# Two transformer layers: windowed sink attention, differential attention, gated feed-forward blocks

A Trainium2 kernel in Tile, and a series of changes to it. Each change is traced through the code, then its result is given.

The kernel carries six tiles of 128 rows, forming sequences of two and four tiles, through two attention mixers and two feed-forward blocks. Operands of the large products are split into high and low F32R parts, and each product is three matmuls into PSUM banks taken from one tag with eight slots. Weights arrive by `load` into a few raw slots, are split by ScalarE and VectorE into rings of five `whi` and `wlo` tiles, and are freed as the products consume them. Between blocks the residual rows `x` are stored in DRAM tiles `x_at[sub + 1][t]` and loaded again. Tile derives the semaphores from the recorded reads and writes, and a slot passes on only after every access to its earlier tile.

## The inputs

The reference program's inputs, by name, type and shape:

~~~text
x_prompt: float32 [1, 256, 1024]
x_sample: float32 [1, 512, 1024]
norm_mix_pre: float32 [2, 1024]
norm_mix_post: float32 [2, 1024]
norm_ffn_pre: float32 [2, 1024]
norm_ffn_post: float32 [2, 1024]
a_w_in: float32 [1, 1024, 1536]
a_w_o: float32 [1, 1024, 1024]
a_sinks: float32 [1, 16]
b_w_in: float32 [1, 1024, 3072]
b_w_o: float32 [1, 1024, 1024]
b_lambda_q1: float32 [1, 64]
b_lambda_k1: float32 [1, 64]
b_lambda_q2: float32 [1, 64]
b_lambda_k2: float32 [1, 64]
b_subln: float32 [1, 128]
ffn_w_gate_up: float32 [2, 1024, 5632]
ffn_w_down: float32 [2, 2816, 1024]
~~~

## The kernel

This version passes the check below. Parts that the changes do not touch are left out, as marked.

~~~python
import math
from contextlib import ExitStack
import concourse.bass as bass
import concourse.tile as tile
from concourse import mybir
from concourse._compat import with_exitstack
from concourse.masks import make_identity
F32 = mybir.dt.float32
F32R = mybir.dt.float32r
BF16 = mybir.dt.bfloat16
AF = mybir.ActivationFunctionType
ALU = mybir.AluOpType
AX = mybir.AxisListType
PSUM = bass.MemoryType.PSUM
P = 128
D = 1024
KT = D // P
HD = 64
DFF = 2816
NCH = DFF // P
NPAIR = NCH // 2
DOWN = ("b11", "t1", "t2", "b22", "t3", "t4")
RING = 5
NGRP = (NPAIR + 1) // 2
RAW = {"w": 2, "y": 2, "tt": 2, "rb": 2}
AHEAD = 4
TAIL = 3
SEQS = ((0, 2), (2, 4))
NT = 6
HALF = 384
EPS = 1e-6
MASK = -3.0e38
LAMBDA_INIT = 0.8 - 0.6 * math.exp(-0.3)
def seq_of(t):
    for first, n in SEQS:
        if first <= t < first + n:
            return first, n
    raise ValueError(t)
# ... lines 39 to 58 left out
):
    nc = tc.nc
    const = ctx.enter_context(tc.tile_pool(name="const", bufs=1))
    dram = ctx.enter_context(tc.tile_pool(name="dram", bufs=1, space=bass.MemoryType.DRAM))
    xpool = ctx.enter_context(tc.tile_pool(name="xpool", bufs=2))
    wpool = ctx.enter_context(tc.tile_pool(name="wpool", bufs=6))
    gpool = ctx.enter_context(tc.tile_pool(name="gpool", bufs=1))
    hpool = ctx.enter_context(tc.tile_pool(name="hpool", bufs=1))
    scr = ctx.enter_context(tc.tile_pool(name="scr", bufs=3))
    small = ctx.enter_context(tc.tile_pool(name="small", bufs=8))
    ps = ctx.enter_context(tc.tile_pool(name="ps", bufs=8, space=PSUM))
    def bank(name):
        return ps.tile([P, 512], F32, tag="ps", name=name)
    ident = const.tile([P, P], F32, name="ident")
    make_identity(nc, ident)
    ident_r = const.tile([P, P], F32R, name="ident_r")
    nc.vector.tensor_copy(out=ident_r, in_=ident)
    ident_b = const.tile([P, P], BF16, name="ident_b")
    nc.vector.tensor_copy(out=ident_b, in_=ident)
    masks = []
    for name, step, mult in (("mask_l", 1, -1), ("mask_r", -1, 1)):
        m = const.tile([P, P], BF16, name=name)
# ... lines 81 to 86 left out
    cos_sb = const.tile([P, 4, HD], F32, name="cos_sb")
    sin_sb = const.tile([P, 4, HD], F32, name="sin_sb")
    mhalf = const.tile([P, 8], F32, name="mhalf")
    nc.vector.memset(mhalf, -0.5)
    eps_sb = const.tile([P, 2], F32, name="eps_sb")
    nc.vector.memset(eps_sb[:, 0:1], EPS)
    nc.vector.memset(eps_sb[:, 1:2], P * EPS)
    sink = const.tile([P, 16], F32, name="sink")
    nsink = const.tile([P, 16], F32, name="nsink")
    subl = const.tile([P, 1], F32, name="subl")
    nlam = const.tile([P, 1], F32, name="nlam")
    def small_inputs():
# ... lines 99 to 102 left out
        lam_in = const.tile([P, 4, HD], F32, name="lam_in")
        nc.sync.dma_start(out=lam_in, in_=lams.partition_broadcast(P))
        lam_parts.append(lam_in)
    lam_parts = []
    def small_tables():
# ... lines 108 to 110 left out
        lprod = const.tile([P, 2, HD], F32, name="lprod")
        nc.vector.tensor_tensor(out=lprod, in0=lam_in[:, 0:2, :], in1=lam_in[:, 2:4, :], op=ALU.mult)
        lsum = const.tile([P, 2], F32, name="lsum")
        nc.vector.tensor_reduce(out=lsum, in_=lprod, axis=AX.X, op=ALU.add)
        lexp = const.tile([P, 2], F32, name="lexp")
        nc.scalar.activation(out=lexp, in_=lsum, func=AF.Exp)
        nc.vector.scalar_tensor_tensor(
            out=nlam, in0=lexp[:, 1:2], scalar=-LAMBDA_INIT, in1=lexp[:, 0:1],
            op0=ALU.add, op1=ALU.subtract,
        )
    raw_src, units = [], []
    def plain(src, n):
        units.append(("plain", len(raw_src), n))
        raw_src.append((src, n, "w"))
    for gi in range(4):
        for i in range(4):
            plain(wa[gi, i], 768)
    for n2 in range(2):
        for i in range(4):
# ... lines 130 to 157 left out
    raws, parts, b22s = {}, {}, {}
    state = {"dma": 0, "split": 0, "used": 0, "w": 0, "y": 0, "tt": 0, "rb": 0}
    tpool, dpool = [None], [None]
    quarters = {"tt": [], "rb": []}
    def load(dst, src):
        with ExitStack() as after:
            if dpool[0] is not None:
                after.enter_context(tc.issue_after(state["load"].ins))
            state["load"] = nc.sync.dma_start(out=dst, in_=src)
    def fetch(upto=None):
        while state["dma"] < (len(raw_src) if upto is None else upto):
            i = state["dma"]
            src, n, home = raw_src[i]
            if upto is None and (state[home] >= RAW[home] or home in quarters and dpool[0] is None):
                break
            if RAW["w"] <= i < 4:
                raw = first.tile([P, 768], F32, name=f"wraw{i}")
            elif home == "y":
                raw = new_y(f"wraw{i}")
            elif home in quarters:
                small_one = n < 1024
                raw = dpool[0].tile(
                    [P, n], F32, tag=home + "s" * small_one, name=f"{home}{i}", bufs=1 if small_one else NPAIR // 2)
            else:
                raw = wpool.tile([P, 1024], F32, tag="wraw", name=f"wraw{i}", bufs=RAW["w"])
            if not RAW["w"] <= i < 4:
                state[home] += 1
            load(raw[:, :n], src)
            raws[i] = raw
            state["dma"] += 1
    def two_parts(hi, lo, src):
        state["raw_hi"] = nc.scalar.copy(out=hi, in_=src)
        state["raw_lo"] = nc.vector.tensor_tensor(out=lo, in0=src, in1=hi.bitcast(F32), op=ALU.subtract)
    def prepare(upto):
        while state["split"] < min(upto, len(units)):
# ... lines 193 to 196 left out
            hi = wpool.tile([P, 1024], F32R, tag="whi", name=f"whi{i}", bufs=RING)
            lo = wpool.tile([P, 1024], F32R, tag="wlo", name=f"wlo{i}", bufs=RING)
# ... lines 199 to 202 left out
            elif kind in DOWN:
                raw = raws[r][:, :n] if kind != "t4" else None
                if kind in ("b11", "t1"):
# ... lines 206 to 208 left out
                    state[home] -= 1
                tt = quarters["tt"][0] if kind not in ("b11", "b22") else None
                rb = quarters["rb"][0] if kind in ("b22", "t3") else None
                if kind in ("t1", "t2"):
                    nc.vector.tensor_tensor(out=tt, in0=raw, in1=tt, op=ALU.subtract)
                src = {"b11": raw, "b22": raw, "t3": rb}.get(kind, tt)
            else:
                g, u = (raws[j] for j in r)
                b11, b21, b12, b22 = g[:, :512], g[:, 512:], u[:, :512], u[:, 512:]
                both = xpool.tile([P, 1024], F32R, tag="x", name=f"b22{i}")
                b22s[i] = both[:, :512], both[:, 512:]
                two_parts(*b22s[i], b22)
                nc.vector.tensor_tensor(out=b11, in0=b12, in1=b11, op=ALU.subtract)
                nc.vector.tensor_tensor(out=b12, in0=b12, in1=b22, op=ALU.subtract)
                nc.vector.tensor_tensor(out=b22, in0=b22, in1=b11, op=ALU.subtract)
                nc.vector.tensor_tensor(out=b21, in0=b21, in1=b22, op=ALU.subtract)
                src = u
            with ExitStack() as after:
# ... lines 227 to 251 left out
    def take(n):
        i = state["used"]
        state["used"] += n
        prepare(i + n)
        return [parts.pop(j) for j in range(i, i + n)]
    def free(n_live):
        prepare(state["used"] - n_live + RING)
    def split(hi, lo, src):
        state["hi"] = nc.scalar.copy(out=hi, in_=src)
        state["lo"] = nc.vector.tensor_tensor(out=lo, in0=src, in1=hi.bitcast(F32), op=ALU.subtract)
    def product_steps(out, pairs, start=True, stop=True, more=False):
        last = len(pairs) - 1
        def step(i):
            (ah, al), (bh, bl) = pairs[i]
            nc.tensor.matmul(out, ah, bh, start=start and i == 0, stop=False, skip_group_check=more)
            nc.tensor.matmul(out, ah, bl, start=False, stop=False, skip_group_check=more)
            nc.tensor.matmul(out, al, bh, start=False, stop=stop and i == last, skip_group_check=more)
        return [lambda i=i: step(i) for i in range(len(pairs))]
    def products(out, pairs, start=True, stop=True, more=False):
        for s in product_steps(out, pairs, start, stop, more):
            s()
# ... lines 273 to 281 left out
    def weave(a, b):
        na, nb = len(a), len(b)
        ia = ib = 0
        while ia < na or ib < nb:
# ... lines 286 to 288 left out
            else:
                b[ib]()
                ib += 1
    def placed(a, at, b):
        out = []
        for i in range(len(b) + 1):
            out += [s for s, k in zip(a, at) if k == i] + b[i:i + 1]
        return out
    def rstd(ss, eps, name):
        w = ss.shape[1]
        r = small.tile([P, 8], F32, tag="rstd", name=f"rstd_{name}")
        state["rstd"] = nc.scalar.activation(out=r[:, :w], in_=ss, func=AF.Identity, bias=eps)
        nc.gpsimd.tensor_tensor(out=r[:, :w], in0=r[:, :w], in1=mhalf[:, :w], op=ALU.pow)
        return r[:, :w]
    def row_rstd(src, junk, name):
        ss = small.tile([P, 1], F32, tag="ss", name=f"ss_{name}")
        nc.scalar.activation(out=junk, in_=src, func=AF.Square, scale=D ** -0.5, accum_out=ss)
        return rstd(ss, eps_sb[:, 0:1], name)
    def scaled(y, src, r, g):
        state["scaled"] = nc.vector.scalar_tensor_tensor(out=y, in0=src, scalar=r, in1=g, op0=ALU.mult, op1=ALU.mult)
    def new_y(name):
        return scr.tile([P, D], F32, tag="y", name=f"y_{name}")
    def gain(src, tag, name):
        g = gpool.tile([P, D], F32, tag=tag, name=f"{tag}{name}")
        nc.sync.dma_start(out=g, in_=src.partition_broadcast(P))
        return g
    h_hi = [hpool.tile([P, KT, HALF], F32R, name=f"hhi{i}") for i in range(2)]
    h_lo = [hpool.tile([P, KT, HALF], F32R, name=f"hlo{i}") for i in range(2)]
    def htile(t, k):
        half, at = t // 3, (t % 3) * P
        return h_hi[half][:, k, at:at + P], h_lo[half][:, k, at:at + P]
    x_in = [xp[t * P:(t + 1) * P, :] if t < 2 else xs[(t - 2) * P:(t - 1) * P, :] for t in range(NT)]
    x_out = [yp[t * P:(t + 1) * P, :] if t < 2 else ys[(t - 2) * P:(t - 1) * P, :] for t in range(NT)]
    x_at = [x_in]
    for i in range(3):
        x_at.append([dram.tile([P, D], F32, name=f"xd{i}_{t}") for t in range(NT)])
    x_at.append(x_out)
    def load_x(sub, t):
        x = xpool.tile([P, D], F32, tag="x", name=f"x{sub}_{t}")
        nc.sync.dma_start(out=x, in_=x_at[sub][t])
        return x
    def transposes(src, t, name, scale=None):
        half, at = t // 3, (t % 3) * P
        def step(b):
            tp = bank(f"tp_{name}_{b}")
            for j in range(4):
                k = 4 * b + j
                nc.tensor.transpose(tp[:, j * P:(j + 1) * P], src[:, k * P:(k + 1) * P], ident)
            v = tp.rearrange("p (k n) -> p k n", k=4)
            h4 = h_hi[half][:, 4 * b:4 * b + 4, at:at + P]
            l4 = h_lo[half][:, 4 * b:4 * b + 4, at:at + P]
            if scale is None:
                split(h4, l4, v)
            else:
                nc.scalar.activation(out=h4, in_=v, func=AF.Copy, scale=scale)
                nc.vector.scalar_tensor_tensor(
                    out=l4, in0=v, scalar=scale, in1=h4.bitcast(F32), op0=ALU.mult, op1=ALU.subtract)
        return [lambda: step(0), lambda: step(1)]
    def combine(src, t, name, comb, o):
        at = (t % 3) * P
        def turn(b):
            tp = bank(f"tp_{name}_{b}")
            for j in range(4):
                k = 4 * b + j
                nc.tensor.transpose(tp[:, j * P:(j + 1) * P], src[:, k * P:(k + 1) * P], ident)
            return tp
        v4 = lambda v: v.rearrange("p (k n) -> p k n", k=4)
        into = lambda half, b: tuple(v[half][:, 4 * b:4 * b + 4, at:at + P] for v in (h_hi, h_lo))
        if t < 3:
            for b in range(2):
                tp = turn(b)
                split(*into(0, b), v4(tp))
                nc.scalar.copy(out=o[t][:, b * 512:(b + 1) * 512], in_=tp)
            return
        a11, a12 = o[t - 3][:, :512], o[t - 3][:, 512:]
        s1, a22, s3, s2 = o[t][:, :512], o[t][:, 512:], src[:, :512], src[:, 512:]
        tp1, tp0 = turn(1), turn(0)
        nc.scalar.copy(out=a22, in_=tp1)
        split(*into(1, 1), v4(tp1))
        nc.vector.tensor_tensor(out=s1, in0=tp0, in1=a22, op=ALU.add)
        nc.vector.tensor_tensor(out=s3, in0=tp0, in1=a11, op=ALU.subtract)
        nc.vector.tensor_tensor(out=s2, in0=s1, in1=a11, op=ALU.subtract)
        split(*(v[:, :, at:at + P] for v in comb["s2"]), v4(s2))
        split(*into(1, 0), v4(s3))
        split(*(v[:, :, at:at + P] for v in comb["s1"]), v4(s1))
        nc.vector.tensor_tensor(out=a12, in0=a12, in1=s2, op=ALU.subtract)
        split(*(v[:, :, at:at + P] for v in comb["s4"]), v4(a12))
    def finish(sub, t, o, ssy, x, g, comb):
        r = {}
        m, (ss, y) = o[t], ssy
        def stage_a():
            with tc.high_priority():
                r[0] = rstd(ss[:, 1:2], ss[:, 0:1], f"post{sub}_{t}")
        def stage_b():
            with tc.high_priority():
                state["add"] = nc.vector.scalar_tensor_tensor(
                    out=x, in0=m, scalar=r[0], in1=x, op0=ALU.mult, op1=ALU.add)
                if g is not None:
                    r[1] = row_rstd(x, y, f"pre{sub + 1}_{t}")
            nc.sync.dma_start(out=x_at[sub + 1][t], in_=x)
        def stage_c():
            with tc.high_priority():
                scaled(y, x, r[1], g)
        def stage_d():
            if comb is not None:
                combine(y, t, f"h{sub + 1}_{t}", comb, o)
                return
            for s in transposes(y, t, f"h{sub + 1}_{t}"):
                s()
        return [stage_a, stage_b] + ([stage_c, stage_d] if g is not None else [])
    def last_tile(sub, t, m, ssy, x, r):
        halves = [slice(0, 512), slice(512, 1024)]
        for c, q in zip(halves, (nc.sync, nc.scalar)):
            nc.vector.scalar_tensor_tensor(
                out=x[:, c], in0=m[:, c], scalar=r, in1=x[:, c], op0=ALU.mult, op1=ALU.add)
            q.dma_start(out=x_at[sub + 1][t][:, c], in_=x[:, c])
    def staged(sub, units, o, sq, g, comb=None):
        st = []
        for i, t in enumerate((0, 3, 1, 2, 4, 5) if comb is not None else range(NT)):
            x = load_x(sub, t)
            units[t][0]()
            if i >= 2 and g is not None:
                st[i - 2][2]()
            if i >= 1:
                st[i - 1][1]()
            units[t][1]()
            if i >= 2 and g is not None:
                st[i - 2][3]()
            if g is None and t == NT - 1:
                last_tile(sub, t, o[t], sq[t], x, sq["last"])
                break
            st.append(finish(sub, t, o, sq[t], x, g, comb))
            st[i][0]()
        if g is None:
            return []
        return [st[NT - 2][2], st[NT - 1][1], st[NT - 2][3], st[NT - 1][2], st[NT - 1][3]]
    def rope(ap, dst, src, n, t, name):
        pos = t - seq_of(t)[0]
        t1 = ap.tile([P, n, HD], F32, tag="rope1", name=f"r1_{name}", bufs=1)
        t2 = ap.tile([P, n, HD], F32, tag="rope2", name=f"r2_{name}", bufs=1)
        h = HD // 2
        nc.vector.tensor_tensor(
            out=t1[:, :n], in0=src, in1=cos_sb[:, pos:pos + 1, :].broadcast_to([P, n, HD]), op=ALU.mult)
        nc.vector.tensor_tensor(
            out=t2[:, :n, :h], in0=src[:, :, h:], in1=sin_sb[:, pos:pos + 1, :h].broadcast_to([P, n, h]), op=ALU.mult)
        nc.vector.tensor_tensor(
            out=t2[:, :n, h:], in0=src[:, :, :h], in1=sin_sb[:, pos:pos + 1, h:].broadcast_to([P, n, h]), op=ALU.mult)
        nc.vector.tensor_tensor(out=dst, in0=t1[:, :n], in1=t2[:, :n], op=ALU.add)
    def column_blocks(taken, width):
        return [tuple(w[:, j * width:(j + 1) * width] for w in s) for s in taken for j in range(2)]
    def out_unit(t, wk, o, n2, gp, sq, name):
        pm = bank(name)
        steps = product_steps(pm, [(htile(t, k), wk[k]) for k in range(KT)])
        if t == NT - 1:
            steps = releasing(steps, 4)
        return steps + [lambda: project_end(t, pm, o, n2, gp, sq, name)]
    def project_end(t, pm, o, n2, gp, sq, name):
            if n2 == 0:
                ss, junk = small.tile([P, 2], F32, tag="sso", name=f"ss_{name}"), o[t][:, 512:]
# ... lines 448 to 457 left out
    def mixer_a(gp, g_next, first_steps, o):
        with ExitStack() as st:
            ap = st.enter_context(tc.tile_pool(name="apool", bufs=1, side="right", reuse_waits="tile"))
            kh, kl, vv, q, wk = {}, {}, {}, {}, {}
            pending = {}
            def unit(i):
                gi, t = divmod(i, NT)
                first, n = seq_of(t)
                if t == 0:
                    wk[gi] = column_blocks(take(4), HALF)
                elif t in (2, 4):
                    free(6 - t // 2)
                pm = bank(f"pqa_{i}")
                steps = product_steps(pm[:, :HALF], [(htile(t, k), wk[gi][k]) for k in range(KT)])
                if t == NT - 1:
                    steps = releasing(steps, 4, 2)
                def end():
                    if t == first:
                        vv[gi, first] = ap.tile([P, n, HD], F32, tag=f"v{first}", name=f"va{gi}_{first}", bufs=2)
                    nc.scalar.copy(out=vv[gi, first][:, t - first], in_=pm[:, 320:384])
                    qk = ap.tile([P, 5, HD], F32, tag="qk", name=f"qk{i}", bufs=2)
                    rope(ap, qk, pm[:, :320].rearrange("p (n d) -> p n d", d=HD), 5, t, f"a{i}")
                    sp = ap.tile([P, 6, 2, HD], F32R, tag="sp", name=f"sp{i}", bufs=2)
                    nc.scalar.copy(out=sp[:, 0:4, 0], in_=qk[:, 0:4])
                    nc.scalar.copy(out=sp[:, 4], in_=qk[:, 4:5].broadcast_to([P, 2, HD]))
                    nc.vector.tensor_tensor(
                        out=sp[:, 0:4, 1], in0=qk[:, 0:4], in1=sp.bitcast(F32)[:, 0:4, 0], op=ALU.subtract)
                    nc.vector.tensor_tensor(
                        out=sp[:, 5], in0=qk[:, 4:5].broadcast_to([P, 2, HD]), in1=sp.bitcast(F32)[:, 4], op=ALU.subtract)
                    def turn():
                        if t == first:
                            kh[gi, first] = ap.tile([P, n * P], F32R, tag=f"kh{first}", name=f"kha{gi}_{first}")
                            kl[gi, first] = ap.tile([P, n * P], F32R, tag=f"kl{first}", name=f"kla{gi}_{first}")
                        q[i] = ap.tile([P, 4, P], F32R, tag="q", name=f"qa{i}", bufs=4)
                        tq, tk = ps.tile([P, 512], F32R, tag="ps", name=f"tqa{i}"), ps.tile([P, 512], F32R, tag="ps", name=f"tka{i}")
                        at = slice((t - first) * P, (t - first + 1) * P)
                        for j in range(2):
                            nc.tensor.transpose(tk[:, j * P:(j + 1) * P], sp[:, 4 + j].rearrange("p a d -> p (a d)"), ident_r)
                        for j in range(4):
                            nc.tensor.transpose(tq[:, j * P:(j + 1) * P], sp[:, j].rearrange("p a d -> p (a d)"), ident_r)
                        nc.scalar.copy(out=kh[gi, first][:, at], in_=tk.bitcast(F32)[:, 0:P])
                        nc.scalar.copy(out=kl[gi, first][:, at], in_=tk.bitcast(F32)[:, P:2 * P])
                        nc.scalar.copy(out=q[i].rearrange("p h n -> p (h n)"), in_=tq.bitcast(F32))
                    pending[i] = turn
                return steps + [end]
            blocks = {}
            def score(i, j):
                gi, t = divmod(i, NT)
                first, n = seq_of(t)
                k0, k1 = max(first, t - 1), min(first + n, t + 2)
# ... lines 508 to 510 left out
                left, right = k0 < t, k1 > t + 1
                nc.tensor.matmul(s, q[i][:, j], kh[gi, first][:, keys], start=True, stop=False)
                nc.tensor.matmul(s, q[i][:, j], kl[gi, first][:, keys], start=False, stop=not (left or right))
                if left:
                    nc.tensor.matmul(s[:, :P], ident_b, masks[0], start=False, stop=not right)
                if right:
                    nc.tensor.matmul(s[:, (nk - 1) * P:], ident_b, masks[1], start=False, stop=True)
                mx = small.tile([P, 1], F32, tag="mx", name=f"mx{i}_{j}")
                nc.vector.tensor_reduce(out=mx, in_=s, axis=AX.X, op=ALU.max)
                h = gi * 4 + j
                negm = small.tile([P, 1], F32, tag="negm", name=f"negm{i}_{j}")
                nc.vector.tensor_scalar(
                    out=negm, in0=mx, scalar1=-HD ** -0.5, scalar2=nsink[:, h:h + 1], op0=ALU.mult, op1=ALU.min)
                if j % 2 == 0:
                    e2[0] = new_y(f"e{i}_{j}")
                e = e2[0][:, j % 2 * 512:j % 2 * 512 + nk * P]
                den = small.tile([P, 2], F32, tag="den", name=f"den{i}_{j}")
                nc.scalar.activation(
                    out=e, in_=s, func=AF.Exp, bias=negm, scale=HD ** -0.5, accum_out=den[:, 0:1])
                nc.scalar.activation(out=den[:, 1:2], in_=negm, func=AF.Exp, bias=sink[:, h:h + 1])
                blocks[i, j] = e, den
            e2 = {}
            def normalize(i, j):
                e, den = blocks[i, j]
                nc.vector.tensor_tensor(out=den[:, 0:1], in0=den[:, 0:1], in1=den[:, 1:2], op=ALU.add)
                nc.vector.reciprocal(out=den[:, 0:1], in_=den[:, 0:1])
                nc.vector.tensor_scalar(out=e, in0=e, scalar1=den[:, 0:1], scalar2=None, op0=ALU.mult)
            eTs = {}
            def turn_e(i, j):
# ... lines 540 to 542 left out
                for c in range(nk):
                    nc.tensor.transpose(tp[:, c * P:(c + 1) * P], e[:, c * P:(c + 1) * P], ident)
                if j == 0:
                    eTs[i] = ap.tile([P, 3, 2, 2, P], F32, tag="eT", name=f"eT{i}", bufs=2)
                nc.scalar.copy(
                    out=eTs[i][:, :nk, j % 2, j // 2], in_=tp[:, :nk * P].rearrange("p (c n) -> p c n", c=nk))
            def values(i):
                gi, t = divmod(i, NT)
                first, n = seq_of(t)
                k0, k1 = max(first, t - 1), min(first + n, t + 2)
                po, eT = bank(f"poa{i}"), eTs.pop(i)
                for c in range(k1 - k0):
                    for r in range(2):
                        nc.tensor.matmul(
                            po[r * HD:(r + 1) * HD, :256], vv[gi, first][:, k0 + c - first],
                            eT[:, c, r].rearrange("p h n -> p (h n)"), start=(c == 0), stop=(c == k1 - k0 - 1))
                nc.scalar.copy(out=o[t][:, gi * 256:(gi + 1) * 256], in_=po[:, :256])
            def split_o(t):
                half, at = t // 3, (t % 3) * P
                split(h_hi[half][:, :, at:at + P], h_lo[half][:, :, at:at + P],
                      o[t].rearrange("p (k n) -> p k n", k=KT))
            LAG = 4
# ... lines 565 to 567 left out
            def item(n):
                if n < n_items:
                    score(*items[n])
                if 1 <= n <= n_items:
                    normalize(*items[n - 1])
                if 3 <= n <= n_items + 2:
                    turn_e(*items[n - 3])
# ... lines 575 to 605 left out
    def project(o, layer, sub, turn_o, gp, g_next, wk, sq, done):
        gs = ExitStack()
        gpool2 = gs.enter_context(tc.tile_pool(name=f"comb{layer}", bufs=1, side="right", reuse_waits="tile"))
        comb = {
            n: tuple(gpool2.tile([P, 4, HALF], F32R, name=f"{n}{part}_{layer}") for part in ("hi", "lo"))
            for n in ("s1", "s2", "s4")}
        for t in range(done, NT):
            if turn_o is not None and t + 1 < NT:
                for s in turn_o(t + 1):
                    s()
# ... lines 616 to 619 left out
        for t in range(NT):
            steps = []
            def half(i, t=t, steps=steps):
                if i == 0:
                    steps += out_unit(t, wk, o, 1, gp, sq, f"po{layer}_1_{t}")
                n = len(steps) // 2
                for s in (steps[:n] if i == 0 else steps[n:]):
                    s()
            units[t] = [lambda half=half: half(0), lambda half=half: half(1)]
        return staged(sub, units, o, sq, g_next, comb), comb, gpool2, gs
    def mixer_b(gp, g_next, first_steps, o):
        with ExitStack() as st:
            ap = st.enter_context(tc.tile_pool(name="bpool", bufs=1, side="right", reuse_waits="tile"))
            ssh = [ap.tile([P, 8], F32, name=f"ssh{t}") for t in range(NT)]
            kk, vv, q, wk = {}, {}, {}, {}
            pending = {}
            def unit(i):
# ... lines 637 to 645 left out
                def end():
                    if t == first:
                        vv[h, first] = ap.tile([P, n, P], F32, tag=f"v{first}", name=f"vb{h}_{first}", bufs=2)
                    nc.scalar.copy(out=vv[h, first][:, t - first], in_=pm[:, 256:384])
                    qk = ap.tile([P, 4, HD], F32, tag="qk", name=f"bqk{i}", bufs=2)
                    rope(ap, qk, pm[:, :256].rearrange("p (n d) -> p n d", d=HD), 4, t, f"b{i}")
                    sp = ap.tile([P, 5, 2, HD], F32R, tag="sp", name=f"bsp{i}", bufs=2)
                    s4 = sp.rearrange("p a b d -> p (a b) d")
                    k2 = qk[:, 2:4].rearrange("p c (o d) -> p c o d", o=1).broadcast_to([P, 2, 2, HD])
                    nc.scalar.copy(out=s4[:, 0:4:3], in_=qk[:, 0:2])
                    nc.scalar.copy(out=sp[:, 2:4], in_=k2)
                    nc.vector.tensor_tensor(
                        out=s4[:, 1:3], in0=qk[:, 0:2], in1=s4.bitcast(F32)[:, 0:4:3], op=ALU.subtract)
                    nc.vector.tensor_tensor(
                        out=sp[:, 4], in0=qk[:, 2:4], in1=sp.bitcast(F32)[:, 2:4, 0], op=ALU.subtract)
                    def turn():
                        if t == first:
                            kk[h, first] = ap.tile([P, 3, n * P], F32R, tag=f"k{first}", name=f"kb{h}_{first}")
                        q[i] = ap.tile([P, 2, P], F32R, tag="q", name=f"qb{i}", bufs=5)
                        tq, tk = ps.tile([P, 512], F32R, tag="ps", name=f"tqb{i}"), ps.tile([P, 512], F32R, tag="ps", name=f"tkb{i}")
                        at = slice((t - first) * P, (t - first + 1) * P)
                        for j in range(3):
                            nc.tensor.transpose(tk[:, j * P:(j + 1) * P], sp[:, 2 + j].rearrange("p a d -> p (a d)"), ident_r)
                        for j in range(2):
                            nc.tensor.transpose(tq[:, j * P:(j + 1) * P], sp[:, j].rearrange("p a d -> p (a d)"), ident_r)
                        nc.scalar.copy(out=kk[h, first][:, :, at], in_=tk.bitcast(F32)[:, :3 * P].rearrange("p (k n) -> p k n", k=3))
                        nc.vector.tensor_copy(out=q[i].rearrange("p h n -> p (h n)"), in_=tq.bitcast(F32)[:, :256])
                    pending[i] = turn
                return steps + [end]
            blocks = {}
            def score(i):
                h, t = divmod(i, NT)
                first, n = seq_of(t)
                den = small.tile([P, 2], F32, tag="den", name=f"bden{i}")
                es = []
                e2 = scr.tile([P, D], F32, tag="y", name=f"be{i}")
                ss = [bank(f"bsc{i}_{c}")[:, :n * P] for c in range(2)]
                for c in range(2):
                    nc.tensor.matmul(ss[c], q[i][:, c], kk[h, first][:, c], start=True, stop=False)
                for c, rows in enumerate((slice(0, HD), slice(HD, P))):
                    nc.tensor.matmul(ss[c], q[i][rows, c], kk[h, first][rows, 2], start=False, stop=True)
                for c, s in enumerate(ss):
                    mx = small.tile([P, 1], F32, tag="mx", name=f"bmx{i}_{c}")
                    nc.vector.tensor_reduce(out=mx, in_=s, axis=AX.X, op=ALU.max)
                    nc.vector.tensor_scalar(out=mx, in0=mx, scalar1=-HD ** -0.5, scalar2=None, op0=ALU.mult)
                    e = e2[:, c * 512:c * 512 + 512]
                    nc.scalar.activation(
                        out=e[:, :n * P], in_=s, func=AF.Exp, bias=mx, scale=HD ** -0.5,
                        accum_out=den[:, c:c + 1])
                    es.append(e)
                rden = small.tile([P, 2], F32, tag="rden", name=f"rden{i}")
                nc.vector.reciprocal(out=rden, in_=den)
                rho = small.tile([P, 1], F32, tag="rho", name=f"rho{i}")
# ... lines 699 to 706 left out
            def turn_e(i):
                first, n = seq_of(i % NT)
                a, _ = blocks[i]
                tp = bank(f"tpa{i}")
                for c in range(n):
                    nc.tensor.transpose(tp[:, c * P:(c + 1) * P], a[:, c * P:(c + 1) * P], ident)
                aT = ap.tile([P, 512], F32, tag="eT", name=f"aT{i}", bufs=2)
                nc.scalar.copy(out=aT[:, :n * P], in_=tp[:, :n * P])
                aTs[i] = aT
            def values(i):
# ... lines 717 to 721 left out
                for c in range(n):
                    nc.tensor.matmul(
                        po[:, :P], aT[:, c * P:(c + 1) * P], vv[h, first][:, c],
                        start=(c == 0), stop=(c == n - 1))
                oh = o[t][:, h * P:(h + 1) * P]
                nc.scalar.activation(out=oh, in_=po[:, :P], func=AF.Copy, scale=rden[:, 0:1])
                sq = ap.tile([P, P], F32, tag="sq", name=f"sq{i}")
                nc.scalar.activation(out=sq, in_=oh, func=AF.Square, accum_out=ssh[t][:, h:h + 1])
                if h >= 6:
                    hs = slice(0, 7) if h == 6 else slice(7, 8)
                    r = rstd(ssh[t][:, hs], eps_sb[:, 1:2], f"sub{i}")
                    ov = o[t].rearrange("p (h d) -> p h d", d=P)[:, hs]
                    rb = r.rearrange("p (h o) -> p h o", o=1).broadcast_to([P, hs.stop - hs.start, P])
# ... lines 735 to 783 left out
    def ffn(layer, later, comb, cpool, cstack, ostack, gains):
        sub = 2 * layer + 1
        at_hand = [
            dram.tile([P, 7, min(2, NPAIR - 2 * g), HALF], F32, name=f"act{layer}_{g}") for g in range(NGRP)]
# ... lines 788 to 792 left out
        def mul(banks, c, name, a, unit, part, more=False):
            if not more:
                banks[c] = bank(f"{name}{layer}_{c}")[:, :HALF]
            ah, al = a_ops[a]
            products(banks[c], [
                (tuple(v[:, part * 512 + k * P:part * 512 + (k + 1) * P] for v in unit), (ah[:, k], al[:, k]))
                for k in range(4)], not more, True, more)
        def temp(tag, c, bufs, pool=None, shape=(P, HALF)):
            return (pool or tpool[0]).tile(list(shape), F32, tag=tag, name=f"{tag}{layer}_{c}", bufs=bufs)
        def p1(c, unit):
            mul(X, c, "px", "a11", unit, 0)
            sv[c] = temp("sv", c, AHEAD + 1, cpool)
            nc.scalar.copy(out=sv[c], in_=X[c])
        def p2(c, unit):
            mul(X, c, "px", "a12", unit, 1, True)
            ga[c] = temp("ga", c, AHEAD + 1, cpool)
            nc.scalar.activation(out=ga[c], in_=X.pop(c), func=AF.Silu)
        def p6(c, unit):
            mul(Y, c, "py", "s2", unit, 1)
            u2[c] = temp("u2", c, 1)
            nc.scalar.copy(out=u2[c], in_=Y[c])
            nc.vector.tensor_tensor(out=u2[c], in0=u2[c], in1=sv[c], op=ALU.add)
        def p7(c, unit):
            mul(Y, c, "py", "s3", unit, 0, True)
            u3[c] = temp("u3", c, 1)
            nc.scalar.copy(out=u3[c], in_=Y.pop(c))
            nc.vector.tensor_tensor(out=u3[c], in0=u3[c], in1=sv.pop(c), op=ALU.add)
        def p5(c, unit):
            mul(W, c, "pw", "s1", unit, 0)
            if c % 2 == 0:
                out[c // 2] = temp("st", c, 2, shape=(P, 7, HALF))
            nc.scalar.copy(out=out[c // 2][:, 5 + c % 2], in_=W[c])
        def c22(c):
            v = out[c // 2][:, 5 + c % 2]
            nc.vector.tensor_tensor(out=v, in0=v, in1=u3[c], op=ALU.add)
        def p4(c, unit):
            mul(Z, c, "pz", "a22", unit, 1)
        def c21(c):
            u = u3.pop(c)
            nc.vector.tensor_tensor(out=u, in0=u, in1=Z.pop(c), op=ALU.add)
            nc.scalar.activation(out=u, in_=u, func=AF.Silu)
            gated(c, u)
        def gated(c, u):
            v = out[c // 2][:, 5 + c % 2]
            nc.vector.tensor_tensor(out=v, in0=v, in1=u, op=ALU.mult)
        def p3(c):
            mul(W, c, "pw", "s4", b22s.pop(u1_at[c]), 0, True)
            first_half(c)
        def first_half(c):
            u, v = u2.pop(c), out[c // 2]
            nc.vector.tensor_tensor(out=u, in0=W.pop(c), in1=u, op=ALU.add)
            nc.vector.tensor_tensor(out=v[:, 1 - c % 2], in0=u, in1=ga.pop(c), op=ALU.mult)
            if c % 2 and c < AHEAD:
                operands(c)
# ... lines 847 to 854 left out
        def kept(name, c, b):
            v = cpool.tile([P, HALF], F32, tag="sv", name=f"{name}{layer}_{c}", bufs=AHEAD + 1)
            nc.scalar.copy(out=v, in_=b)
            return v
        def q1(c, unit):
            mul(Y, c, "py", "a11", unit, 0)
            sv[c] = kept("sv", c, Y[c])
        def q2(c, unit):
            mul(X, c, "px", "a12", unit, 1)
            v = ga[c] = temp("ga", c, AHEAD + 1, cpool)
            nc.vector.tensor_tensor(out=v, in0=X.pop(c), in1=sv.pop(c), op=ALU.add)
            nc.scalar.activation(out=v, in_=v, func=AF.Silu)
        def q6(c, unit):
            mul(Y, c, "py", "s2", unit, 1, True)
            u2[c] = kept("ku", c, Y[c])
        def q5(c, unit):
            mul(W, c, "pw", "s1", unit, 0)
            sv[c] = kept("kw", c, W[c])
        def q7(c, unit):
            mul(Y, c, "py", "s3", unit, 0, True)
            u3 = kept("kv", c, Y[c])
            if c % 2 == 0:
                out[c // 2] = temp("st", c, 2, shape=(P, 7, HALF))
            nc.vector.tensor_tensor(out=out[c // 2][:, 5 + c % 2], in0=u3, in1=sv.pop(c), op=ALU.add)
        def q4(c, unit):
            mul(Y, c, "py", "a22", unit, 1, True)
            u = temp("u3", c, 1)
            nc.scalar.activation(out=u, in_=Y.pop(c), func=AF.Silu)
            gated(c, u)
            if c % 2:
                operands(c)
# ... lines 886 to 897 left out
        tpool.append(steps.enter_context(tc.tile_pool(name=f"steps{layer}", bufs=1, reuse_waits="tile")))
# ... lines 899 to 901 left out
        def take_u1(c):
            u1_at[c] = state["used"]
            return take(1)[0]
# ... lines 905 to 933 left out
        with ExitStack() as st:
            dp = st.enter_context(tc.tile_pool(name=f"down{layer}", bufs=1, reuse_waits="tile"))
            acts.pool = dpool[0] = dp
            y = [dp.tile([P, D], F32, name=f"yf{layer}_{t}") for t in range(NT)]
# ... lines 938 to 950 left out
            def half_end(t, c, src, second):
                other = left if c is right else right
                if not second:
                    sq[t] = small.tile([P, 2], F32, tag="sso", name=f"ss_{layer}_{t}"), None
# ... lines 955 to 963 left out
            def begin(t):
                x_of[t] = xpool.tile([P, D], F32, tag="x", name=f"x{sub}_{t}")
                load(x_of[t], x_at[sub][t])
            def stage(t, n):
                if t not in fin:
                    fin[t] = finish(sub, t, y, sq[t], x_of[t], g_next, None)
                if n < len(fin[t]):
                    fin[t][n]()
            def add(t, c, b):
                nc.vector.tensor_tensor(out=y[t][:, c], in0=b, in1=y[t][:, c], op=ALU.add)
            def keep(t, c, b):
                nc.scalar.copy(out=y[t][:, c], in_=b)
            def banks(name, n=3):
                return {i: bank(f"{name}{layer}_{i}") for i in range(n)}
            def one(p, g, into, first=False, last=False):
                wk = {g: take(1)[0]}
                run(p, [g], wk, range(3), into, first, last)
                acts.used(1)
                free(0)
            def whole(p, into, events):
                for g in range(NGRP):
                    one(p, g, into, p in (0, 1, 2) and g == 0, g == NGRP - 1)
                    for e in events.get(g, ()):
                        e()
            do = lambda f, *a: lambda: f(*a)
            X = banks("px2_")
            whole(0, X, {})
            V = banks("pv")
            whole(1, V, {0: [do(keep, i, left, X[i]) for i in range(3)]})
            X = None
            W = banks("pw2_")
# ... lines 995 to 1024 left out
            def last_product(i, gs, wk, first=False, last=False, parts=(0, 1)):
                if final and i == 2:
                    for k in parts:
                        run(6, gs, wk, [i], {i: V2[k]}, first, last, 256, 256 * k, False)
                else:
                    run(6, gs, wk, [i], V, False, last)
# ... lines 1031 to 1073 left out
            ss4 = small.tile([P, 4], F32, tag="ss4", name="ss4")
# ... lines 1075 to 1089 left out
    class Acts:
        def __init__(self, at_hand, layer):
            self.at, self.layer, self.n, self.done, self.pool, self.got = at_hand, layer, 0, 0, None, {}
            self.user = {}
        def slot(self, q):
            return q % 8 if q < 5 * NGRP else 4 + (q - 5 * NGRP + 2) % 4
        def prepare(self, upto, forced=True):
            total = 7 * NGRP
            while self.n < min(upto, total):
# ... lines 1099 to 1105 left out
                if q < 2:
                    raw = xpool.tile(shape, F32, tag="x", name=f"araw{name}")
                else:
                    raw = self.pool.tile(shape, F32, tag="araw", name=f"araw{name}", bufs=2)
                load(raw, self.at[g][:, p])
                if q < 2:
                    hi = scr.tile(shape, F32R, tag="y", name=f"ahi{name}")
                    lo = (xpool if q else scr).tile(shape, F32R, tag="x" if q else "y", name=f"alo{name}")
# ... lines 1114 to 1118 left out
                else:
                    hi, lo = (
                        self.pool.tile(
# ... lines 1122 to 1127 left out
        def of(self, p, g):
            self.prepare(p * NGRP + g + 1)
            return self.got[p * NGRP + g]
        def used(self, n):
            self.done += n
            self.prepare(self.done + 2 * TAIL, False)
    warm = const.tile([P, 1], F32, name="warm")
    nc.scalar.activation(out=warm, in_=mhalf[:, 0:1], func=AF.Square)
    head = ctx.enter_context(ExitStack())
    first = head.enter_context(tc.tile_pool(name="first", bufs=1))
# ... lines 1138 to 1146 left out
    def enter(t):
        x = xs_sb[t]
        y_in[t] = new_y(f"pre0_{t}")
        scaled(y_in[t], x, row_rstd(x, y_in[t], f"pre0_{t}"), g_in)
# ... lines 1151 to 1172 left out
    def rows(name):
        stack = ExitStack()
        pool = stack.enter_context(tc.tile_pool(name=name, bufs=1, reuse_waits="tile"))
        return [pool.tile([P, D], F32, name=f"{name}{t}") for t in range(NT)], stack
    def gains(i):
        post = gain(g_post[i], "gpost", str(i))
        return post, gain(g_pre[i + 1], "gpre", str(i + 1)) if i < 3 else None
# ... lines 1180 to 1195 left out
    def groups(w, n):
        return c(w.reshape(4, 2, P, n, HALF).transpose(3, 0, 2, 1, 4).reshape(n, 4, P, 2 * HALF))
# ... lines 1198 to 1203 left out
    def halves(w):
        nk = w.shape[0] // 256
        return w.reshape(nk, 2, P, 2, 512).transpose(3, 0, 2, 1, 4).reshape(2, nk, P, 1024)
# ... lines 1207 to 1223 left out
def kernel(**inputs):
# ... lines 1225 to 1229 left out
    args = [
        nc.dram_tensor(f"in_{n}", a.shape, mybir.dt.from_np(a.dtype), kind="ExternalInput").ap()
        for n, a in arrays.items()
    ]
    outs = [
        nc.dram_tensor(n, s, F32, kind="ExternalOutput").ap() for n, s in (("yp", (256, D)), ("ys", (512, D)))
# ... lines 1236 to 1242 left out
~~~

## The check

Each version is built for the chip and then run in the instruction-level simulator with its race detector on. The run must end, and the outputs must be finite and agree with the reference within bounds. A version can fail by a data race (a PSUM bank conflict among them), a semaphore race, a deadlock, NaN or inf, wrong values, a read of memory that it has not written, or a refusal by the build. The simulator fills memory that was never written with NaN and refuses most reads of bytes that still belong to an earlier tile. Tile gives a tile its slot at its first write; tiles of one tag take their slots in the order in which the code first writes them, while other ready work may be reordered; a deadlock over slots is found when the kernel is built.

## Change 1, to the kernel above

~~~diff
--- before.py
+++ after.py
@@ -385,7 +385,7 @@
                     out=x, in0=m, scalar=r[0], in1=x, op0=ALU.mult, op1=ALU.add)
                 if g is not None:
                     r[1] = row_rstd(x, y, f"pre{sub + 1}_{t}")
-            nc.sync.dma_start(out=x_at[sub + 1][t], in_=x)
+            (nc.sync if g is None else nc.gpsimd).dma_start(out=x_at[sub + 1][t], in_=x)
         def stage_c():
             with tc.high_priority():
                 scaled(y, x, r[1], g)
~~~

The intermediate store of `x` into `x_at[sub + 1][t]` in `stage_b` moves from the sync queue to the gpsimd queue whenever `g` is not None. Two things are to be checked: whether every later load of `x_at[sub + 1][t]` on the sync queue waits for the gpsimd store's completion, and whether the `xpool` slot of `x` is reused only after that store has read it.

`x_at[1]` to `x_at[3]` are `dram.tile([P, D], F32, name=f"xd{i}_{t}")`: eighteen separately named tiles, one slot each. They are read back by `load_x` and by `begin`, both from `x_at[sub][t]`. Tile records the store as the writer, so each reader gets a wait on the store's semaphore. The Trainium skill's page "DMA: Bandwidth & Descriptors" says that one queue does not order two DMAs and that only the full 16 increments mean the data has landed. The sync queue never supplied this order, so leaving it loses nothing. The store is a plain F32 copy, which gpsimd may issue.

`x` comes from tag `"x"` with `bufs=2`, and its release depends on every access, the gpsimd store included. The next write to that slot therefore follows the store's completion, and `scaled(y, x, r[1], g)` only reads `x`. The store waits for the add, and the add waits for `r[0]`, whose gpsimd `ALU.pow` belongs to `stage_a`. That `pow` precedes the store by dependency, so the gpsimd queue closes no circle.

Verdict: it passes the check.

Result: the version passed the check.

## Change 2, to the kernel above

This one passes the check and is taken as given; a later change starts from it.

~~~diff
--- before.py
+++ after.py
@@ -161,7 +161,7 @@
     quarters = {"tt": [], "rb": []}
     def load(dst, src):
         with ExitStack() as after:
-            if dpool[0] is not None:
+            if "load" in state:
                 after.enter_context(tc.issue_after(state["load"].ins))
             state["load"] = nc.sync.dma_start(out=dst, in_=src)
     def fetch(upto=None):
~~~

## Change 3, on top of change 2

~~~diff
--- before.py
+++ after.py
@@ -310,7 +310,7 @@
         return scr.tile([P, D], F32, tag="y", name=f"y_{name}")
     def gain(src, tag, name):
         g = gpool.tile([P, D], F32, tag=tag, name=f"{tag}{name}")
-        nc.sync.dma_start(out=g, in_=src.partition_broadcast(P))
+        load(g, src.partition_broadcast(P))
         return g
     h_hi = [hpool.tile([P, KT, HALF], F32R, name=f"hhi{i}") for i in range(2)]
     h_lo = [hpool.tile([P, KT, HALF], F32R, name=f"hlo{i}") for i in range(2)]
@@ -664,7 +664,7 @@
                         q[i] = ap.tile([P, 2, P], F32R, tag="q", name=f"qb{i}", bufs=5)
                         tq, tk = ps.tile([P, 512], F32R, tag="ps", name=f"tqb{i}"), ps.tile([P, 512], F32R, tag="ps", name=f"tkb{i}")
                         at = slice((t - first) * P, (t - first + 1) * P)
-                        for j in range(3):
+                        for j in range(2):
                             nc.tensor.transpose(tk[:, j * P:(j + 1) * P], sp[:, 2 + j].rearrange("p a d -> p (a d)"), ident_r)
                         for j in range(2):
                             nc.tensor.transpose(tq[:, j * P:(j + 1) * P], sp[:, j].rearrange("p a d -> p (a d)"), ident_r)
~~~

The `gain` DMAs go through `load` and join its issue order, and `turn` in `mixer_b` transposes two blocks of `sp` into `tk` instead of three. Two things are to be checked: whether every column of `tk` read by the copy into `kk[h, first]` is written by a transpose of that `turn`, and whether each `gpool` slot frees without needing a load chained behind its `gain`.

In `turn` of `mixer_b`, `tk` is one 512-column bank of tag `"ps"`. With `range(2)` the transposes of `sp[:, 2]` and `sp[:, 3]` write columns 0 to 255. The copy into `kk[h, first][:, :, at]` still reads `tk.bitcast(F32)[:, :3 * P]`, columns 0 to 383. Columns 256 to 383 belonged to `sp[:, 4]`, the low part of the keys, and nothing in this tile writes them.

The tag has eight slots, all used many times by then, so those columns hold an earlier tile's bytes. The simulator refuses the read at the first `turn`. A chip is harmed too: the Trainium skill's page "PSUM — Partial Sum Buffer" says that bytes a matmul does not write keep their old data, and `score` would multiply them as `kk[h, first][rows, 2]`.

A `gain` tile is read in `stage_c` by `scaled(y, x, r[1], g)`. In `staged` that `x` comes from `load_x`, whose own `nc.sync.dma_start` lies outside the chain. The new edge therefore does not hold that load behind a `gain`, and it writes no column of `tk`.

Verdict: it reads memory that it has not written, or goes out of bounds.

Result: the version read memory that it had not written, or went out of bounds.

~~~text
RuntimeError: Attempt to read data for psum tensor tkb0_8716 (id: 421) accessed memory that's potentially conflicting with
  - pqb_0_8536 (line 71, id: 410)
~~~

## Change 4, to the kernel above

This one passes the check and is taken as given; later changes start from it.

~~~diff
--- before.py
+++ after.py
@@ -310,7 +310,7 @@
         return scr.tile([P, D], F32, tag="y", name=f"y_{name}")
     def gain(src, tag, name):
         g = gpool.tile([P, D], F32, tag=tag, name=f"{tag}{name}")
-        nc.sync.dma_start(out=g, in_=src.partition_broadcast(P))
+        load(g, src.partition_broadcast(P))
         return g
     h_hi = [hpool.tile([P, KT, HALF], F32R, name=f"hhi{i}") for i in range(2)]
     h_lo = [hpool.tile([P, KT, HALF], F32R, name=f"hlo{i}") for i in range(2)]
~~~

## Change 5, on top of change 4

~~~diff
--- before.py
+++ after.py
@@ -161,7 +161,7 @@
     quarters = {"tt": [], "rb": []}
     def load(dst, src):
         with ExitStack() as after:
-            if dpool[0] is not None:
+            if "load" in state:
                 after.enter_context(tc.issue_after(state["load"].ins))
             state["load"] = nc.sync.dma_start(out=dst, in_=src)
     def fetch(upto=None):
@@ -491,12 +491,14 @@
                         q[i] = ap.tile([P, 4, P], F32R, tag="q", name=f"qa{i}", bufs=4)
                         tq, tk = ps.tile([P, 512], F32R, tag="ps", name=f"tqa{i}"), ps.tile([P, 512], F32R, tag="ps", name=f"tka{i}")
                         at = slice((t - first) * P, (t - first + 1) * P)
-                        for j in range(2):
-                            nc.tensor.transpose(tk[:, j * P:(j + 1) * P], sp[:, 4 + j].rearrange("p a d -> p (a d)"), ident_r)
+                        nc.tensor.transpose(tk[:, :P], sp[:, 4].rearrange("p a d -> p (a d)"), ident_r)
                         for j in range(4):
                             nc.tensor.transpose(tq[:, j * P:(j + 1) * P], sp[:, j].rearrange("p a d -> p (a d)"), ident_r)
-                        nc.scalar.copy(out=kh[gi, first][:, at], in_=tk.bitcast(F32)[:, 0:P])
-                        nc.scalar.copy(out=kl[gi, first][:, at], in_=tk.bitcast(F32)[:, P:2 * P])
+                        tkf = tk.bitcast(F32)
+                        nc.scalar.copy(out=kh[gi, first][:HD, at], in_=tkf[:HD, :P])
+                        nc.scalar.copy(out=kh[gi, first][HD:, at], in_=tkf[:HD, :P])
+                        nc.scalar.copy(out=kl[gi, first][:HD, at], in_=tkf[HD:, :P])
+                        nc.vector.tensor_copy(out=kl[gi, first][HD:, at], in_=tkf[HD:, :P])
                         nc.scalar.copy(out=q[i].rearrange("p h n -> p (h n)"), in_=tq.bitcast(F32))
                     pending[i] = turn
                 return steps + [end]
@@ -649,26 +651,30 @@
                     nc.scalar.copy(out=vv[h, first][:, t - first], in_=pm[:, 256:384])
                     qk = ap.tile([P, 4, HD], F32, tag="qk", name=f"bqk{i}", bufs=2)
                     rope(ap, qk, pm[:, :256].rearrange("p (n d) -> p n d", d=HD), 4, t, f"b{i}")
-                    sp = ap.tile([P, 5, 2, HD], F32R, tag="sp", name=f"bsp{i}", bufs=2)
+                    sp = ap.tile([P, 4, 2, HD], F32R, tag="sp", name=f"bsp{i}", bufs=2)
                     s4 = sp.rearrange("p a b d -> p (a b) d")
-                    k2 = qk[:, 2:4].rearrange("p c (o d) -> p c o d", o=1).broadcast_to([P, 2, 2, HD])
                     nc.scalar.copy(out=s4[:, 0:4:3], in_=qk[:, 0:2])
-                    nc.scalar.copy(out=sp[:, 2:4], in_=k2)
+                    nc.scalar.copy(out=sp[:, 2], in_=qk[:, 2:4])
                     nc.vector.tensor_tensor(
                         out=s4[:, 1:3], in0=qk[:, 0:2], in1=s4.bitcast(F32)[:, 0:4:3], op=ALU.subtract)
                     nc.vector.tensor_tensor(
-                        out=sp[:, 4], in0=qk[:, 2:4], in1=sp.bitcast(F32)[:, 2:4, 0], op=ALU.subtract)
+                        out=sp[:, 3], in0=qk[:, 2:4], in1=sp.bitcast(F32)[:, 2], op=ALU.subtract)
                     def turn():
                         if t == first:
                             kk[h, first] = ap.tile([P, 3, n * P], F32R, tag=f"k{first}", name=f"kb{h}_{first}")
                         q[i] = ap.tile([P, 2, P], F32R, tag="q", name=f"qb{i}", bufs=5)
                         tq, tk = ps.tile([P, 512], F32R, tag="ps", name=f"tqb{i}"), ps.tile([P, 512], F32R, tag="ps", name=f"tkb{i}")
                         at = slice((t - first) * P, (t - first + 1) * P)
-                        for j in range(3):
+                        for j in range(2):
                             nc.tensor.transpose(tk[:, j * P:(j + 1) * P], sp[:, 2 + j].rearrange("p a d -> p (a d)"), ident_r)
                         for j in range(2):
                             nc.tensor.transpose(tq[:, j * P:(j + 1) * P], sp[:, j].rearrange("p a d -> p (a d)"), ident_r)
-                        nc.scalar.copy(out=kk[h, first][:, :, at], in_=tk.bitcast(F32)[:, :3 * P].rearrange("p (k n) -> p k n", k=3))
+                        tkf, k3 = tk.bitcast(F32), kk[h, first]
+                        nc.scalar.copy(out=k3[:, 2, at], in_=tkf[:, P:2 * P])
+                        nc.scalar.copy(out=k3[:HD, 0, at], in_=tkf[:HD, :P])
+                        nc.vector.tensor_copy(out=k3[HD:, 0, at], in_=tkf[:HD, :P])
+                        nc.scalar.copy(out=k3[:HD, 1, at], in_=tkf[HD:, :P])
+                        nc.vector.tensor_copy(out=k3[HD:, 1, at], in_=tkf[HD:, :P])
                         nc.vector.tensor_copy(out=q[i].rearrange("p h n -> p (h n)"), in_=tq.bitcast(F32)[:, :256])
                     pending[i] = turn
                 return steps + [end]
~~~

All `load` DMAs are chained from the first one, and both mixers transpose fewer key blocks, filling `kh`, `kl` and two of the three planes of `kk` by half-partition copies. Two things are to be checked: whether rows `HD:` of `tk` in `mixer_a` hold the low part of the key that `kl` needs, and whether every chained `load` gets its slot without work that needs a later load.

In `mixer_a`, `sp[:, 4]` is filled from `qk[:, 4:5].broadcast_to([P, 2, HD])`, so its 128 columns are the rounded key twice. The low part is written to `sp[:, 5]`. The single remaining transpose takes `sp[:, 4]`, so rows 0 to 63 and rows 64 to 127 of `tk` both hold the high part. `kl` is copied in both halves from `tkf[HD:, :P]`, which is the high part again, and `sp[:, 5]` reaches no bank.

`score` accumulates `q[i][:, j]` against `kh` and then against `kl`. The sum becomes twice the query times the high key, where the low key should add a small correction. The maximum and `AF.Exp` both take this doubled score, so the attention weights are wrong. `mixer_b` is consistent: there `sp[:, 3]` does hold both low parts.

In the chain, `fetch` called without `upto` stops at `state[home] >= RAW[home]`, and `free` prepares to `state["used"] - n_live + RING`, so unit j asks for a ring slot once unit j - 5 is no longer live. The edges order DMAs only and leave `kl` as it is: the outputs are wrong.

Verdict: it gives wrong values.

Result: the version gave wrong values.

~~~text
output 0 (1, 256, 1024): relative error 5.902e-01 (under 2e-2 is asked for); farthest at (0, 235, 941): 4.38615608215332 for -1.762005090713501
output 1 (1, 512, 1024): relative error 6.138e-01 (under 2e-2 is asked for); farthest at (0, 88, 308): 2.352745532989502 for -4.78357458114624
~~~
